# A change to a kernel

A Trainium2 kernel in raw Bass. Each change is traced through the code before it is run; then its result is given, and at the end why.

## The inputs

From the reference program:

~~~python
D_MODEL = 1024
BATCH = 1
SEQ = 256
DEPTH = 2
HEAD_DIM = 64
A_HEADS = 8
A_KV_HEADS = 2
A_WIDTH = A_HEADS * HEAD_DIM
A_KV_WIDTH = A_KV_HEADS * HEAD_DIM
IDX_HEADS = 4
IDX_DIM = 64
IDX_SCALE = (IDX_HEADS * IDX_DIM) ** -0.5
TOPK_MAX = 256
POOL_WINDOWS = (2, 4, 8, 16)
POOL_GROUP = 128
POOL_WIDTH = POOL_GROUP * len(POOL_WINDOWS)
EVEN_MIX_WIDTH = A_WIDTH + POOL_WIDTH
EVEN_IN_COLS = A_WIDTH + 2 * A_KV_WIDTH + IDX_HEADS * IDX_DIM + IDX_DIM + IDX_HEADS + POOL_WIDTH
C_HEADS = 16
C_WIDTH = C_HEADS * HEAD_DIM
D_FF = -(-8 * D_MODEL // (3 * 256)) * 256
N_EVEN = (DEPTH + 1) // 2
N_ODD = DEPTH // 2
Q_BLOCK = 128
EPS = 1e-6
DEPTH_2 = 1
RET_HEADS = 4
RET_DK = 128
RET_DV = 256
RET_CHUNK = 128
ROPE_BASE = 10000.0
MOBA_HEADS = 8
MOBA_DH = 64
MOBA_BLOCK = 256
MOBA_TOPK = 3
MOBA_QBLOCK = 64
FFN_HIDDEN = ((8 * D_MODEL + 3 * 256 - 1) // (3 * 256)) * 256
RET_QK = RET_HEADS * RET_DK
RET_V = RET_HEADS * RET_DV
MOBA_W = MOBA_HEADS * MOBA_DH
RMS_EPS = 1e-6
def setup_inputs(seed=0):
    out = dict(first_inputs(seed))
    for name, value in second_inputs(seed + 1).items():
        if name != "x":
            out[name + "_2"] = value
    return out
def setup_inputs(seed=0):
    import zlib
    import numpy as np
    out = dict(_drawn_inputs(seed))
    spreads = {}
    factors = {'ev_q_norm_g': 5.926,
     'ev_k_norm_g': 5.84,
     'norm1_w_2': 6.104,
     'q_norm_w_2': 8.0,
     'k_norm_w_2': 8.0,
     'norm2_w_2': 5.477}
    for name, (base, spread) in spreads.items():
        noise = np.random.default_rng([zlib.crc32(name.encode()), seed]).standard_normal(out[name].shape)
        drawn = base * np.exp(spread * noise) if base else spread * noise
        out[name] = __import__('jax').numpy.asarray(drawn.astype(out[name].dtype))
    for name, factor in factors.items():
        out[name] = (out[name] * factor).astype(out[name].dtype)
    return out
~~~

## The kernel

This version passes the check below. Parts that the changes do not touch are left out, as marked.

~~~python
from contextlib import ExitStack
import concourse.bass as bass
from concourse import mybir
import numpy as np
F32 = mybir.dt.float32
F32R = mybir.dt.float32r
ALU = mybir.AluOpType
ACT = mybir.ActivationFunctionType
AX_X = mybir.AxisListType.X
P = 128
SEQ = 256
NT = SEQ // P
D = 1024
KD = D // P
HD = 64
FF = 2816
FC = 256
FSTEPS = FF // FC
# ... lines 19 to 32 left out
SETS = SET_A, SET_B, SET_C = (0, 1), (2, 3), (4, 5)
TALL_MID = (2, 3, 4, 5)
TALL_ENDS, TALL_SPLIT = (6, 7, 0, 1), (0, 1, 4, 5)
XT_BANKS = ((6, 7), (2, 3))
# ... lines 37 to 42 stand in the diff
def next_pair(p):
    return PAIRS[PAIRS.index(p) + 1]
def pair_before(p):
    return PAIRS[PAIRS.index(p) - 1]
def ffn_order():
    def of_pair(p, *names):
        return [("P", p, n) if isinstance(n, int) else n for n in names]
    return ([("U", 0, 0), ("U", 0, 1), ("U", 1, 0), ("U", 1, 1), ("D", 0)]
            + of_pair(FIRST_PAIR, 1, 5, 6, 2, 3, 7, ("D", 1), 4)
            + of_pair(SECOND_PAIR, 1, ("D", 3), 5, ("D", 2), 6, 2, 3, ("U", 6, 0), 7, ("U", 6, 1), 4)
            + of_pair(THIRD_PAIR, 1, ("D", 5), 5, ("D", 4), 6, 2, 3, 7, ("D", 6), 4)
            + of_pair(LAST_PAIR, 1, ("D", 8), 5, 6, 2, 3, 7, ("D", 7), 4, ("D", 10), ("D", 9)))
FFN_ORDER = ffn_order()
FFN_UNITS = len(FFN_ORDER)
FFN_AT = {name: i for i, name in enumerate(FFN_ORDER)}
DOWNS = [name[1] for name in FFN_ORDER if name[0] == "D"]
DOWN_SEQ = {c: i for i, c in enumerate(DOWNS)}
CONST_COLS = {}
# ... lines 61 to 97 left out
def program(nc, x, norm_mix_g, norm_ffn_g, ev_w_in, ev_w_out, ev_q_norm_g, ev_k_norm_g, ev_pool_w,
# ... lines 99 to 101 left out
    def wide_src(w, c0, n, k0):
        return [(2 * j, n, w[(k0 + 2 * j) * P:(k0 + 2 * j + 2) * P, c0:c0 + n]) for j in range(2)]
    units = []
    def add_wide(w, c0, n=512):
        at = len(units)
        units.extend([wide_src(w, c0, n, 0), wide_src(w, c0, n, 4)])
        return at
    def add_tall(w, pairs):
        at = len(units)
        for p in pairs:
            units.append([(j, D, w[(2 * p + j) * P:(2 * p + j + 1) * P, :]) for j in range(2)])
        return at
    def add_ffn():
        at = len(units)
        units.extend([None] * FFN_UNITS)
# ... lines 117 to 119 left out
    ki, kvqi = (wide_src(w0, 1024, KI_COLS, k0) for k0 in (0, 4)), (wide_src(w0, 512, 512, k0) for k0 in (0, 4))
# ... lines 121 to 124 left out
    U_EOUT = add_tall(ev_w_out[0], (2, 3, 0, 1))
    U_FFN = [add_ffn()]
    U_QKV = [add_wide(od_w_qkv[0], 1024 * part + 512 * half)
             for part, half in ((0, 0), (1, 0), (0, 1), (1, 1), (2, 0), (2, 1))]
    U_OOUT = add_tall(od_w_out[0], range(4))
# ... lines 130 to 147 left out
    U_MOBA = add_tall(w_moba_out_2[0], range(2))
    U_RET = add_tall(w_ret_out_2[0], range(4))
    U_WO = add_tall(w_o_2[0], range(4))
# ... lines 151 to 164 left out
    with ExitStack() as ctx:
        def sb(name, shape, dt=F32):
            return ctx.enter_context(nc.sbuf_tensor(name, shape, dt))
        def sem(name):
            return ctx.enter_context(nc.semaphore(name))
# ... lines 170 to 172 left out
        xs = sb("xs", [P, NT, D])
# ... lines 174 to 179 left out
        gh = sb("gh", [P, 2, 2, SEQ], F32R)
        gl = sb("gl", [P, 2, 2, SEQ], F32R)
# ... lines 182 to 188 left out
        psum = ctx.enter_context(nc.psum_tensor("psum", [P, 8, 512], F32))
# ... lines 190 to 220 left out
        TALLS = {u: i + 1 for i, u in enumerate((U_EOUT, U_FFN[0], U_OOUT, U_FFN[1], U_MOBA, U_RET, U_WO, U_FFN[2]))}
# ... lines 222 to 278 left out
        gate_a = blocks(take(NT * D), NT)
        m_qT = gate_a[:, 0, :].rearrange("p (j t) -> p j t", j=4)
        m_kT = gate_a[:, 1, :].rearrange("p (j t) -> p j t", j=4)
        gate_b = blocks(take(NT * D), NT)
# ... lines 283 to 285 left out
        r_v = blocks(take(NT * D), NT)
        m_x = arena[:, take.at:take.at + UNIT].rearrange("p (k n) -> p k n", k=KD)
        r_gate = blocks(take(NT * D), NT)
# ... lines 289 to 305 left out
        high_ready, low_ready, unit_used = sem("high_ready"), sem("low_ready"), sem("unit_used")
# ... lines 307 to 311 left out
        x_added = sem("x_added")
        wide_ready = [sem("wide_ready_a"), sem("wide_ready_b"), sem("wide_ready_c")]
        tall_part = sem("tall_part")
# ... lines 315 to 347 left out
        ga_b12_in, ga_t_ready, ga_t3_in = sem("ga_b12_in"), sem("ga_t_ready"), sem("ga_t3_in")
        rope_step, roped = sem("rope_step"), sem("roped")
        ropeT_ready, ropeT_copied = sem("ropeT_ready"), sem("ropeT_copied")
        rscore_ready, decayed, ro_ready = sem("rscore_ready"), sem("decayed"), sem("ro_ready")
        gn_step, gn_var_ready, gn_rstd_ready, gn_done = sem("gn_step"), sem("gn_var_ready"), sem("gn_rstd_ready"), sem("gn_done")
        ret_ready, retT_ready, ret_high, ret_low = sem("ret_ready"), sem("retT_ready"), sem("ret_high"), sem("ret_low")
        b_gated, a_gated = sem("b_gated"), sem("a_gated")
        stored = sem("stored")
        def bank(b, c0=0, c1=512):
            return psum[:, b, c0:c1]
        def t_bank(a, j):
            return M_LB[j % 2][0] if a else PT_BANK
        def pv_out(a, j, rows):
            return psum[rows, t_bank(a, j):t_bank(a, j) + NT, TRI:512]
        def probs_of(a, j):
# ... lines 363 to 378 left out
        wide_chunks += [(u, c % 2 if c < 3 else 0, [QKV_READS[c]]) for c, u in enumerate(U_QKV)]
# ... lines 380 to 382 left out
        wide_chunks += [(u, c % 2, [P2_READS[c]]) for c, u in enumerate(U_P2) if not 0 <= c - P2_PAIR < 2]
# ... lines 384 to 390 left out
        def chunk_done(eng, unit, t):
            if t:
                eng.wait_ge(unit_used, unit + 2)
            else:
                s = chunk_set(unit)
                before = sum(1 for u, ss, _ in wide_chunks if ss == s and u < unit)
                steps = (len(PLAIN) - 1) * sum(1 for u in U_FFN if u < unit) if s == 0 else 0
                eng.wait_ge(wide_ready[s], before + steps + 1)
        def step_done(eng, f, c, t):
            if t:
                eng.wait_ge(unit_used, U_FFN[f] + FFN_AT["U", c, 1] + 1)
            else:
                ss = step_set(c)
                before = sum(1 for u, s, _ in wide_chunks if s == ss and u < U_FFN[f])
# ... lines 405 to 409 left out
        def down_seq(f, c):
            return FSTEPS * f + DOWN_SEQ[c]
# ... lines 412 to 428 left out
            return (f_half, f_C21[:, 0:FC]) if c in PAIRS else (f_C12[:, 0:FC], f_C22[:, 0:FC])
        def landed_count(n):
            m = RING_AT[n]
# ... lines 432 to 437 stand in the diff
        PV_MID = {10: (0, 1), 11: (2, 3), 12: (4, 5), 14: (6, 7)}
        A_T_BANK = 6
        MOBA_L = {6: (0, 1), 11: (2, 3)}
# ... lines 441 to 451 left out
        def _(sp):
            def ring_slot_free(n):
                m = RING_AT[n]
                if m >= RING:
                    sp.wait_ge(low_ready, RING_UNITS[m - RING] + 1)
                return m % RING
            def load(n):
                r = ring_slot_free(n)
                for k0, cols, src in units[n]:
                    rows = src.shape[0] // P
                    dst = raw[:, r, k0 * cols:(k0 + rows) * cols].rearrange("p (k c) -> p k c", k=rows)
                    done = first_half_in[HALVED.index(n)] if n in HALVED and k0 == 0 else landed[r]
                    sp.dma_start(dst, src.rearrange("(k p) c -> p k c", p=P)).then_inc(done, 16)
            def up_quarter(f, dst, c, second, done):
                dst = dst.rearrange("p (k c) -> p k c", k=4)
                for j in range(2):
                    src = FFN_W[f][j][second * 4 * P:(second + 1) * 4 * P, c * FC:(c + 1) * FC]
                    sp.dma_start(dst[:, :, j * FC:(j + 1) * FC], src.rearrange("(k p) c -> p k c", p=P)).then_inc(done, 16)
            def load_up(f, c, second):
                r = ring_slot_free(U_FFN[f] + FFN_AT["U", c, second])
                up_quarter(f, raw[:, r, :], c, second, landed[r])
            def load_down(f, c):
                r = ring_slot_free(U_FFN[f] + FFN_AT["D", c])
                for j in range(2):
                    sp.dma_start(raw[:, r, j * D:(j + 1) * D], FFN_W[f][2][c * FC + j * P:c * FC + (j + 1) * P, :]
                                 ).then_inc(landed[r], 16)
            def load_ffn(f):
                n0 = U_FFN[f]
                p = FIRST_PAIR
                def low_is_made(*unit):
                    sp.wait_ge(low_ready, n0 + FFN_AT[unit] + 1)
# ... lines 483 to 491 left out
                def load_x21(p):
                    low_is_made("P", pair_before(p), 2)
                    sp.wait_ge(t_ready, sums_made(f, pair_before(p), 4))
# ... lines 495 to 498 left out
                sp.wait_ge(low_ready, ARENA_FREE[f])
# ... lines 500 to 529 left out
            ARENA_FREE = (U_EOUT + 5, U_FFN[1] + 1, U_WO + 3)
            for t, q in FIRST_ORDER:
                sp.dma_start(xs[:, t, q * 512:(q + 1) * 512], x[0, t * P:(t + 1) * P, q * 512:(q + 1) * 512]
                             ).then_inc(x_in[t][q], 16)
            def load_consts(first, last, done):
                c0, c1 = CONST_COLS[first][0], sum(CONST_COLS[last])
                sp.dma_start(cst[:, c0:c1], consts[:, c0:c1]).then_inc(done, 16)
# ... lines 537 to 547 left out
            while n < N_UNITS:
                if n in ga_block_read:
                    sp.wait_ge(ga_t_ready, ga_block_read[n])
                if n == U_GA[1]:
                    sp.wait_ge(logits_ready, 8)
                    dst = GA_X12.rearrange("p (k c) -> p k c", k=4)
                    for k0, cols, src in wide_src(W2, GA_COLS[1], 512, 0):
                        sp.dma_start(dst[:, k0:k0 + 2, :], src.rearrange("(k p) c -> p k c", p=P)).then_inc(ga_b12_in, 16)
                if not in_ring(n) and n in U_GA.values():
                    n += 1
                elif n in U_FFN:
                    load_ffn(U_FFN.index(n))
                    n += FFN_UNITS
# ... lines 561 to 571 stand in the diff
                if m == 1:
                    pool.wait_ge(first_gain_T, 1)
                else:
                    pool.wait_ge(xn_ready, 4 * (k_before[m] - 1))
# ... lines 576 to 579 left out
            def row_rstd(k, e):
                for t in range(NT):
                    i = 2 * k + t
                    pool.wait_ge(sumsq_ready, 2 * e + t + 1)
                    nc.gpsimd.tensor_scalar(msq[:, i:i + 1], sumsq[:, i:i + 1], 1.0 / D, EPS,
                                            ALU.mult, ALU.add).then_inc(msq_ready, 1)
# ... lines 586 to 593 left out
            def load_small():
                with nc.allow_non_contiguous_dma(reason="gains of a head: one element per partition"):
                    for i, g in enumerate((ev_q_norm_g, ev_k_norm_g, q_norm_w_2, k_norm_w_2)):
# ... lines 597 to 601 left out
            def split_low(n):
                pool.wait_ge(high_ready, n + 1)
                pool.wait_ge(low_ready, n)
                nc.gpsimd.tensor_tensor(low[:, n % RING, :], raw[:, n % RING, :], high[:, n % RING, :].bitcast(F32), ALU.subtract
                                        ).then_inc(low_ready, 1)
            def weight_sums(f):
                for p in PAIRS:
                    pool.wait_ge(t_ready, sums_made(f, p, 1))
                    block = b12_block(p).rearrange("p (k c) -> p k c", k=4)
                    for j in range(2):
                        src = FFN_W[f][j][4 * P:D, (p + 1) * FC:(p + 2) * FC]
                        pool.dma_start(block[:, :, j * FC:(j + 1) * FC], src.rearrange("(k p) c -> p k c", p=P), accum_op=ALU.add
# ... lines 614 to 621 left out
            split_low(U_Q + 1)
            pool.wait_ge(topk_step, TOPK_SCORED)
            split_low(U_EOUT)
# ... lines 625 to 637 left out
            for k0, cols, src in wide_src(W2, GA_COLS[1], 512, 4):
                pool.dma_start(dst[:, k0:k0 + 2, :], src.rearrange("(k p) c -> p k c", p=P), accum_op=ALU.add).then_inc(ga_t3_in, 16)
            for t in range(NT):
                pool.wait_ge(gn_var_ready, t + 1)
                nc.gpsimd.tensor_scalar(gn_var[:, t, :], gn_mv[:, t, :, 1], 1.0, GN_EPS,
                                        ALU.mult, ALU.add).then_inc(gn_step, 1)
# ... lines 644 to 649 left out
        def _(act):
            def split_high(n):
# ... lines 652 to 656 left out
                if n >= RING:
                    act.wait_ge(unit_used, n - RING + 1)
                nc.scalar.activation(high[:, n % RING, 0:cols], raw[:, r, 0:cols], ACT.Copy).then_inc(high_ready, 1)
            def block_high(n, src):
                act.wait_ge(unit_used, n - RING + 1)
                nc.scalar.activation(high[:, n % RING, :], src, ACT.Copy).then_inc(high_ready, 1)
            def split_high_halves(n):
                i, r = HALVED.index(n), n % RING
                act.wait_ge(first_half_in[i], 16)
                if n >= RING:
                    act.wait_ge(unit_used, n - RING + 1)
# ... lines 668 to 681 left out
            def row_squares(k, e, t):
                if e:
                    act.wait_ge(x_added, 4 * (e - 1) + 2 * t + 2)
# ... lines 685 to 725 left out
            def softmax_out(a, j):
                act.wait_ge(pv_ready, 4 * a + j + 1)
                nc.scalar.activation(blocks(mh[:, j, :], NT), pv_out(a, j, slice(None)), ACT.Copy).then_inc(pv_high, 1)
# ... lines 729 to 734 left out
            def ffn(f):
                n0 = U_FFN[f]
# ... lines 737 to 743 left out
                def hiddenT(c):
                    s = DOWN_SEQ[c]
                    act.wait_ge(hiddenT_ready, down_seq(f, c) + 1)
                    if s >= 2:
                        act.wait_ge(unit_used, n0 + FFN_AT["D", DOWNS[s - 2]] + 1)
                    nc.scalar.activation(gh[:, s % 2], bank(6).rearrange("p (k n) -> p k n", k=2), ACT.Copy).then_inc(gh_ready, 1)
# ... lines 750 to 753 left out
                def pair_product_done(p, i):
                    act.wait_ge(unit_used, n0 + FFN_AT["P", p, i] + 1)
# ... lines 756 to 776 left out
                def copy_u2(p):
                    act.wait_ge(u2_ready, pairs_done(f, p))
                    nc.scalar.activation(f_C12, bank(7), ACT.Copy).then_inc(u2_copied, 1)
# ... lines 780 to 814 left out
                copy_u2(2)
# ... lines 816 to 834 left out
                copy_u2(4)
# ... lines 836 to 850 left out
                high_t(7, 6)
                high_b21(7)
                fifth_copy(7)
                first_scaled(7)
# ... lines 855 to 862 stand in the diff
                high_b11(9)
                silu_of(7, f_C22, c22_ready)
                down(8)
                hiddenT(8)
# ... lines 867 to 874 left out
                copy_u2(9)
# ... lines 876 to 886 left out
                split_high(n0 + FFN_UNITS)
                split_high(n0 + FFN_UNITS + 1)
# ... lines 889 to 910 left out
            act.wait_ge(unit_used, 3)
# ... lines 912 to 1029 left out
            def ga_done(i):
                act.wait_ge(unit_used, U_GA[i] + 1)
# ... lines 1032 to 1034 left out
            for j in range(2 * len(U_P2)):
                c, last = divmod(j, 2)
# ... lines 1037 to 1073 left out
                if last:
# ... lines 1075 to 1102 left out
                if j == 3:
                    act.wait_ge(mx_step, 8)
                    nc.scalar.activation(mh[:, 4:8, :], m_x[:, 0:4, :], ACT.Copy).then_inc(mx_high, 1)
                    nc.scalar.activation(gh[:].rearrange("p a b n -> p (a b) n"), m_x[:, 4:8, :], ACT.Copy).then_inc(mx_high, 1)
# ... lines 1107 to 1128 left out
                split_high(n + 3)
            x_high(5, None, mh)
            for n in range(U_WO, U_FFN[2]):
                split_high(n + 2)
# ... lines 1133 to 1138 stand in the diff
                if n >= N_UNITS:
                    return
                cols = sum(s.shape[0] // P * c for _, c, s in units[n]) if units[n] else UNIT
                dve.wait_ge(high_ready, n + 1)
                nc.vector.tensor_tensor(low[:, n % RING, 0:cols], raw[:, RING_AT[n] % RING, 0:cols],
                                        high[:, n % RING, 0:cols].bitcast(F32), ALU.subtract).then_inc(low_ready, 1)
# ... lines 1145 to 1156 left out
            def split_low_quarter(n, i):
                dve.wait_ge(high_ready, n + 1)
                c = slice(i * UNIT // 4, (i + 1) * UNIT // 4)
# ... lines 1160 to 1163 left out
            def half(h):
                return slice(h * 512, (h + 1) * 512)
            def x_low(k, t, q, hi=xh, lo=xl):
                dve.wait_ge(xh_ready, nth(k, t, q))
                s = (slice(None), slice(4 * q, 4 * q + 4), slice(t * P, (t + 1) * P))
                nc.vector.tensor_tensor(lo[s], bank(XT_BANKS[t][q]).rearrange("p (k n) -> p k n", k=4),
                                        hi[s].bitcast(F32), ALU.subtract).then_inc(xl_ready, 1)
            def x_parts(k, add, scale, hi=xh, lo=xl, amid={}):
                for h in range(2):
                    add(0, h)
                    scale(0, h)
                add(1, 0)
                scale(1, 0)
                x_low(k, 0, 0, hi, lo)
                add(1, 1)
                scale(1, 1)
                for t, q in ((1, 0), (0, 1), (1, 1)):
                    if (t, q) in amid:
                        split_low(amid[t, q])
                    x_low(k, t, q, hi, lo)
            def tall_done(unit, end, t, h):
                if t and h:
                    dve.wait_ge(unit_used, end)
                else:
                    dve.wait_ge(tall_part, 3 * (TALLS[unit] - 1) + 2 * t + h + 1)
            def residual(unit, end, banks):
                def add(t, h):
                    tall_done(unit, end, t, h)
                    nc.vector.tensor_tensor(xs[:, t, half(h)], bank(banks[2 * t + h]), xs[:, t, half(h)], ALU.add
                                            ).then_inc(x_added, 1)
                return add
            def gained(k, e):
                def scale(t, h):
                    dve.wait_ge(x_added, 4 * (e - 1) + 2 * t + h + 1)
                    dve.wait_ge(gains_in, 16 * e)
                    nc.vector.tensor_tensor(xn[:, t, half(h)], xs[:, t, half(h)], gains[:, half(h)], ALU.mult).then_inc(xn_ready, 1)
                return scale
            def head_sums(events, heads):
                for e in events:
                    dve.wait_ge(head_sq, e + 1)
                    sq = (e_sq if e < 4 else m_sq)[:, e % 2, 0:heads * HD]
                    nc.vector.tensor_reduce(head_ss[:, e, 0:heads], sq.rearrange("p (h d) -> p h d", h=heads),
                                            AX_X, ALU.add).then_inc(head_sum, 1)
                    dve.wait_ge(head_sum, e + 1)
                    nc.vector.tensor_scalar(head_ms[:, e, 0:heads], head_ss[:, e, 0:heads], 1.0 / HD, EPS,
                                            ALU.mult, ALU.add).then_inc(head_ms_ready, 1)
# ... lines 1210 to 1212 left out
            def softmax_max(a, h, lb):
# ... lines 1214 to 1217 left out
                if a:
                    if h >= 4:
                        dve.wait_ge(probsT_ready, 8 + h - 3)
                    for t, (c0, c1) in enumerate(((0, P), (P, TRI))):
                        nc.vector.tensor_tensor_reduce(probs_of(a, h // 2)[:, b, c0:c1], bank(lb[b], c0, c1), causal[:, c0:c1],
# ... lines 1223 to 1246 left out
            def ffn(f):
                n0 = U_FFN[f]
# ... lines 1249 to 1268 left out
                def pair_product_done(p, i):
                    dve.wait_ge(unit_used, n0 + FFN_AT["P", p, i] + 1)
                def low_done(p, i):
                    dve.wait_ge(low_ready, n0 + FFN_AT["P", p, i] + 1)
# ... lines 1273 to 1278 left out
                def t2(p):
# ... lines 1280 to 1285 left out
                    nc.vector.tensor_tensor(XT2, X22, t1_block(p), ALU.add).then_inc(t_ready, 1)
# ... lines 1287 to 1304 left out
                def u2(p):
                    pair_product_done(p, 6)
                    dve.wait_ge(s1_ready, pairs_done(f, p))
                    nc.vector.tensor_tensor(bank(7), bank(7), f_s1, ALU.add).then_inc(u2_ready, 1)
                def c12(p):
                    pair_product_done(p, 3)
                    dve.wait_ge(u2_copied, pairs_done(f, p))
                    nc.vector.tensor_tensor(f_C12, bank(1), f_C12, ALU.add).then_inc(c12_ready, 1)
                def c22(p):
                    pair_product_done(p, 7)
                    dve.wait_ge(s5_ready, pairs_done(f, p))
                    nc.vector.tensor_tensor(f_C22, bank(7), f_C22, ALU.add).then_inc(c22_ready, 1)
# ... lines 1317 to 1496 left out
            def topk_mask(t):
# ... lines 1498 to 1500 left out
                nc.vector.scalar_tensor_tensor(out=selbias[:, cols], in0=hit, scalar=MASKED, in1=mask, op0=ALU.add, op1=ALU.add
# ... lines 1502 to 1522 left out
            split_low(U_EOUT + 1)
# ... lines 1524 to 1536 left out
            split_low(U_EOUT + 3)
            softmax_out(0, 3)
            split_low(U_EOUT + 4)
            x_parts(1, residual(U_EOUT, U_FFN[0], TALL_MID), gained(1, 1), amid={(1, 1): U_EOUT + 5})
            split_low(U_FFN[0] + 2)
            add = ffn(0)
            x_parts(2, add, gained(2, 2), amid={(1, 1): U_QKV[0] + 1})
            split_low(U_QKV[0] + 2)
            def stick_weights(p):
# ... lines 1546 to 1550 left out
                for e in range(2):
                    for c0, c1 in ((0, P), (P, TRI)):
                        stay = o_stay[:, e, c0 + 1:c1][:, ::-1]
                        nc.vector.tensor_tensor_scan(o_later[:, e, c0:c1 - 1][:, ::-1], stay, hold[:, c0 + 1:c1][:, ::-1], 1.0,
# ... lines 1555 to 1575 left out
            def qk_scale(half, f):
                unit = U_QKV[2 * half + f]
                dst = (o_qT, o_kT)[f][:, half].rearrange("p (m j) t -> p m j t", m=2)
                dve.wait_ge(rbc_copied, 1)
                for m in range(2):
                    chunk_done(dve, unit, m)
                    nc.vector.tensor_tensor(dst[:, m], bank(SETS[chunk_set(unit)][m]).rearrange("p (j t) -> p j t", j=2),
                                            o_rstd.unsqueeze(1).to_broadcast([P, 2, SEQ]), ALU.mult).then_inc(qk_scaled, 1)
# ... lines 1584 to 1594 stand in the diff
            add = ffn(1)
            x_parts(4, add, gained(4, 4), amid={(1, 1): U_P2[0] + 1})
            split_low(U_P2[0] + 2)
            dve.wait_ge(rstd_ready, 10)
# ... lines 1599 to 1618 left out
            def mx_lows():
# ... lines 1620 to 1622 left out
                nc.vector.tensor_tensor(gl[:].rearrange("p a b n -> p (a b) n"), m_x[:, 4:8, :],
                                        gh[:].rearrange("p a b n -> p (a b) n").bitcast(F32), ALU.subtract).then_inc(mx_low, 1)
# ... lines 1625 to 1629 left out
            def ga_done(i):
                dve.wait_ge(unit_used, U_GA[i] + 1)
# ... lines 1632 to 1640 left out
            for j in range(2 * len(U_P2)):
                c, last = divmod(j, 2)
                if j == 18:
# ... lines 1644 to 1646 left out
                    split_low(U_GA[2])
                    split_low(U_GA[3])
# ... lines 1649 to 1653 left out
                if j == 19:
                    ga_done(6)
                    dve.wait_ge(s1_ready, gate_pairs_done(0))
                    nc.vector.tensor_tensor(bank(GA_C2), bank(GA_C2), ga_s1, ALU.add).then_inc(u2_ready, 1)
                    block_low(U_GA[7], GA_X12)
                    continue
                if j == 20:
                    ga_done(3)
                    dve.wait_ge(u2_copied, gate_pairs_done(0))
                    nc.vector.scalar_tensor_tensor(out=ga_C12, in0=bank(GA_C12), scalar=r1, in1=ga_C12, op0=ALU.mult, op1=ALU.add
                                                   ).then_inc(c12_ready, 1)
                    block_low(U_GA[4], GA_XT2)
                    split_low(p2_unit(22))
                    continue
                if j == 21:
                    ga_done(7)
                    dve.wait_ge(s5_ready, gate_pairs_done(0))
                    nc.vector.scalar_tensor_tensor(out=ga_C22, in0=bank(GA_C2), scalar=r1, in1=ga_C22, op0=ALU.mult, op1=ALU.add
                                                   ).then_inc(c22_ready, 1)
                    split_low(p2_unit(23))
                    retention_stats()
                    split_low(p2_unit(24))
# ... lines 1676 to 1680 left out
                if j == 16:
                    b22 = ga_raw(3)
                    dve.wait_ge(ga_t_ready, 1)
                    nc.vector.tensor_tensor(GA_XT2, b22, GA_XT1, ALU.add).then_inc(ga_t_ready, 1)
# ... lines 1685 to 1694 left out
                if last and c in (3, 4):
# ... lines 1696 to 1698 left out
                    for t in range(NT):
# ... lines 1700 to 1712 left out
                        nc.vector.tensor_tensor(r_tok[:, t, c - 3, :], r_tok[:, t, c - 3, :], r_half[:, t, :], ALU.add).then_inc(roped, 1)
# ... lines 1714 to 1719 left out
                else:
                    split_low(p2_unit(j) + 3)
                if last and c < 2:
# ... lines 1723 to 1728 left out
                if j == 22:
                    dve.wait_ge(rg_ready, 4)
                    for t in range(NT):
                        dve.wait_ge(gn_rstd_ready, t + 1)
                        for h in range(RET_HEADS):
                            s = slice(h * RET_DV, (h + 1) * RET_DV)
# ... lines 1735 to 1739 left out
            for t in range(NT):
                for q in range(2):
                    dve.wait_ge(ret_high, 2 * t + q + 1)
                    s = (slice(None), slice(4 * q, 4 * q + 4), slice(t * P, (t + 1) * P))
                    nc.vector.tensor_tensor(xl[s], bank(2 + 2 * t + q).rearrange("p (k n) -> p k n", k=4),
                                            xh[s].bitcast(F32), ALU.subtract).then_inc(ret_low, 1)
            split_low(U_MOBA + 3)
            split_low(U_MOBA + 4)
# ... lines 1748 to 1753 left out
            for n in range(U_RET, U_WO - 2):
                split_low(n + 3)
            def gate(t, h):
                tall_done(U_RET, U_WO, t, h)
                nc.vector.tensor_tensor(gate_a[:, t, half(h)], bank(TALL_MID[2 * t + h]), gate_a[:, t, half(h)], ALU.mult
                                        ).then_inc(a_gated, 1)
            def mix(t, h):
# ... lines 1761 to 1763 left out
                nc.vector.tensor_tensor(xn[:, t, half(h)], gate_a[:, t, half(h)], gate_b[:, t, half(h)], ALU.add
                                        ).then_inc(xn_ready, 1)
            x_parts(5, gate, mix, mh, ml, amid={(1, 1): U_WO + 1})
            for n in range(U_WO, U_FFN[2] - 1):
                split_low(n + 2)
# ... lines 1769 to 1777 stand in the diff
                wh, wl = slot_tile(high, n, k, cols)[:, c0:c1], slot_tile(low, n, k, cols)[:, c0:c1]
                nc.tensor.matmul(out, sh, wh, start=start, stop=False, skip_group_check=True)
                nc.tensor.matmul(out, sh, wl, start=False, stop=False, skip_group_check=True)
                return nc.tensor.matmul(out, sl, wh, start=False, stop=stop, skip_group_check=True)
            def with_high(out, n, k, cols, sh, sl, c0, c1, start):
                wh = slot_tile(high, n, k, cols)[:, c0:c1]
                nc.tensor.matmul(out, sh, wh, start=start, stop=False, skip_group_check=True)
                nc.tensor.matmul(out, sl, wh, start=False, stop=False, skip_group_check=True)
            def with_low(out, n, k, cols, sh, c0, c1, stop):
                return nc.tensor.matmul(out, sh, slot_tile(low, n, k, cols)[:, c0:c1], start=False, stop=stop, skip_group_check=True)
            def wait_x(k, t, q):
                pe.wait_ge(xl_ready, nth_low(k, t, q))
            def wide_unit(n, second, banks, cols, done, xk=None, mid=None, free=(), bank_free=None):
                halved = n in HALVED
                def x_tile(kk, t):
                    return slice(None), kk, slice(t * P, (t + 1) * P)
                def high_products(t):
# ... lines 1795 to 1798 left out
                    if xk is not None:
                        wait_x(xk, t, second)
# ... lines 1801 to 1805 left out
                    for k in range(4):
                        kk = 4 * second + k
# ... lines 1808 to 1810 left out
                        with_high(bank(banks[t], 0, cols), n, k, cols, xh[s], xl[s], 0, cols, kk == 0)
                    if mid and t == 0:
                        mid()
                def low_products(t):
# ... lines 1815 to 1819 left out
                    for k in range(4):
                        kk = 4 * second + k
                        if halved and t == 0 and k == 2:
                            pe.wait_ge(low_ready, n + 1)
                        ins = with_low(bank(banks[t], 0, cols), n, k, cols, xh[x_tile(kk, t)], 0, cols, kk == KD - 1)
                    if second and t == 0:
# ... lines 1826 to 1828 left out
                if second:
# ... lines 1830 to 1834 left out
                low_products(1).then_inc(unit_used, 1)
            def wide(unit, second, cols=512, xk=None, mid=None):
                s = chunk_set(unit)
                wide_unit(FIRST_KVQI if unit + second == U_KVQI else unit + second, second, SETS[s], cols, wide_ready[s], xk=xk, mid=mid,
                          free=() if second else reads_before(unit))
            def tall_quarter(n, k0, t, k, start):
                s = (slice(None), k0 + k, slice(t * P, (t + 1) * P))
# ... lines 1842 to 1848 stand in the diff
                    for t, k, h in order:
                        if xk is not None and (k, h) == (0, 0):
                            wait_x(xk, t, k0 // 4)
                        s = (slice(None), k0 + k, slice(t * P, (t + 1) * P))
                        with_high(bank(banks[2 * t + h]), n, k, D, sh[s], sl[s], h * 512, (h + 1) * 512, start and k == 0)
                        if mid and (t, k, h) == (0, 1, 1):
                            mid()
                    pe.wait_ge(low_ready, n + 1)
                    for t, k, h in order:
                        s = (slice(None), k0 + k, slice(t * P, (t + 1) * P))
                        ins = with_low(bank(banks[2 * t + h]), n, k, D, sh[s], h * 512, (h + 1) * 512, False)
                    ins.then_inc(unit_used, 1)
                    return
                pe.wait_ge(low_ready, n + 1)
                order = [(k, h) for h in range(2) for k in range(2)]
# ... lines 1864 to 1869 stand in the diff
                                             start and k == 0, k == 1)
                        if k == 1 and (t, h) != (1, 1):
                            ins.then_inc(tall_part, 1)
                            if late and (t, h) == (1, 0):
                                late()
                    if mid and t == 0:
                        mid()
                ins.then_inc(unit_used, 1)
            def transposes(dst_bank, srcs, done):
                for j, src in enumerate(srcs):
# ... lines 1880 to 1885 left out
            XT_LATE, XT_BEFORE, XT_MID = ((0, 0), (0, 1)), ((1, 0),), ((1, 1),)
            def softmax_logits(lb, qT, kT, masked):
                for t, (c0, c1) in ((1, (P, TRI)), (0, (0, P))):
                    for e in range(2):
                        rows = slice(e * HD, (e + 1) * HD)
                        ins = nc.tensor.matmul(bank(lb[e], c0, c1), qT[rows, t * P:(t + 1) * P], kT[rows, 0:c1 - c0], start=t == 1,
# ... lines 1892 to 1904 left out
            def softmax_pv(a, j, v):
                pe.wait_ge(probsT_copied, 8 * a + 2 * j + 2)
                for q, b, i in ((0, 0, 0), (1, 0, 1), (1, 1, 2)):
                    for e in range(2):
                        dst = pv_out(a, j, slice(e * HD, (e + 1) * HD))[:, q, :]
# ... lines 1910 to 1912 left out
            def ffn(f, xk, late=None):
                n0 = U_FFN[f]
# ... lines 1915 to 1921 left out
                    if down_seq(f, c):
                        pe.wait_ge(gl_ready, down_seq(f, c))
                    rows = hidden_of(c)
                    transposes(6, [rows[t][:, k * P:(k + 1) * P] for k in range(2) for t in range(NT)], hiddenT_ready)
# ... lines 1926 to 1932 stand in the diff
                    for k in range(4):
                        with_high(out, n, k, 512, *tile(k), 0, 512, start and k == 0)
                    pe.wait_ge(low_ready, n + 1)
                    for k in range(4):
                        ins = with_low(out, n, k, 512, tile(k)[0], 0, 512, stop and k == 3)
                    ins.then_inc(unit_used, 1)
                def x_tile(t, q):
                    def tile(k):
                        s = (slice(None), 4 * q + k, slice(t * P, (t + 1) * P))
                        return xh[s], xl[s]
                    return tile
                def sum_tile(i):
                    t, q = {1: (1, 1), 2: (0, 0), 3: (1, 0), 4: (0, 1)}[i]
                    def tile(k):
                        s = (slice(None), 4 * q + k, slice(t * P, (t + 1) * P))
# ... lines 1948 to 1988 left out
                def second_pair(p):
# ... lines 1990 to 1995 left out
                    wide_unit(n0 + FFN_AT["U", 6, 0], 0, SET_A, 512, wide_ready[0],
                              bank_free=((pair_hidden, 4 * pair_seq(f, p) + 1), (c12_ready, pairs_done(f, p))))
                    product_7(p)
                    wide_unit(n0 + FFN_AT["U", 6, 1], 1, SET_A, 512, wide_ready[0])
# ... lines 2000 to 2051 left out
            def index_unit(second):
# ... lines 2053 to 2062 left out
                ins.then_inc(unit_used, 1)
# ... lines 2064 to 2141 left out
            tall_quarter(E0, 4, 1, 1, True).then_inc(unit_used, 1)
# ... lines 2143 to 2155 left out
            tall_quarter(E1, 6, 1, 1, False).then_inc(unit_used, 1)
# ... lines 2157 to 2166 left out
            tall_quarter(E2, 0, 1, 1, False).then_inc(unit_used, 1)
# ... lines 2168 to 2181 left out
            def turned_unit(unit, second, mid):
# ... lines 2183 to 2219 left out
                low_products(1).then_inc(unit_used, 1)
# ... lines 2221 to 2269 left out
            for u in range(16):
# ... lines 2271 to 2278 left out
                def mid():
# ... lines 2280 to 2302 left out
            def ga_product(i, out, sh, sl, start, stop):
# ... lines 2304 to 2310 left out
                ins.then_inc(unit_used, 1)
# ... lines 2312 to 2340 left out
            for j in range(2 * len(U_P2)):
                c, second = divmod(j, 2)
                def mid():
# ... lines 2344 to 2349 left out
                elif c > P2_PAIR:
                    banks = SETS[c % 2]
# ... lines 2352 to 2398 left out
            for p in range(2):
                tall_unit(U_MOBA + p, mh, ml, 2 * p, TALL_ENDS, p == 0, p == 1,
                          mid=(lambda: pe.wait_ge(gates_ready, 8)) if p == 0 else None)
# ... lines 2402 to 2409 left out
            for p in range(4):
                tall_unit(U_WO + p, mh, ml, 2 * p, TALL_SPLIT, p == 0, p == 3, mid=(lambda: xT(5, XT_MID)) if p == 0 else None,
                          xk=5, late=lambda: xT(6, XT_LATE))
# ... lines 2413 to 2432 left out
~~~

## The check

Each version is built for the chip and then run in the instruction-level simulator with its race detector on. The run must end, and the outputs must be finite and agree with the reference within bounds. A version can fail by a data race, a semaphore race, a deadlock, NaN or inf, wrong values, a read of memory that it has not written, or a refusal by the build. The simulator fills memory that was never written with NaN and refuses most reads of bytes that still belong to an earlier tile. The race detector takes semaphore waits and drains, with what follows from them, as order. Queue order serves between TensorE's matmuls and transposes, except in the row-tile case below; on another engine it does not order a compute instruction's write after an earlier compute instruction's read, whatever the distance. It also counts as data races, when nothing orders them, two engines on one PSUM bank and 32-partition quadrant, reads included; two matmuls from different row tiles of one tiling mode into one bank and quadrant; and two Pool instructions in which different Q7 cores both read or both write the same 16 partitions, the cores being counted from each operand's start partition. A wait on an engine's compute instruction covers its earlier compute instructions. Most reads of SBUF or PSUM bytes last written under another tensor's name are refused, padding included.

## Change 1, to the kernel above

~~~diff
--- before.py
+++ after.py
@@ -37,6 +37,7 @@
 E_LB, M_LB = (0, 1), ((4, 5), (6, 7))
 KW_BANK, KW_T_BANK = 4, 5
 PT_BANK = 6
+LAST_COLS = 256
 PAIRS = FIRST_PAIR, SECOND_PAIR, THIRD_PAIR, LAST_PAIR = (2, 4, 7, 9)
 PLAIN = (0, 1, 6)
 DVE_SUMS = (1, 2, 4)
@@ -432,6 +433,7 @@
             return 32 * (m // RING + 1) - 16 * sum(1 for u in HALVED if u <= n and u % RING == m % RING)
         Q_T_BEFORE, Q_T_BANK, RBC_BANK = 3, 4, 6
         SCALED_AT = {4: (0, 1), 6: (1, 0), 8: (1, 1)}
+        LAST_SCALED = max(SCALED_AT)
         Z_BEFORE = {6 + p: (p, p + 1) for p in range(0, 8, 2)}
         WEIGHTS_AT = {6 + p: p for p in range(8)}
         A_T_BEFORE = {7 + p: p for p in range(8)}
@@ -561,11 +563,10 @@
                 else:
                     load(n)
                     n += 1
-            for t in range(NT):
-                for h in range(2):
-                    sp.wait_ge(x_added, 4 * 5 + 2 * t + h + 1)
-                    sp.dma_start(out[0, t * P:(t + 1) * P, h * 512:(h + 1) * 512], xs[:, t, h * 512:(h + 1) * 512]).then_inc(stored, 16)
-            sp.wait_ge(stored, 16 * 2 * NT)
+            for i, (t, c0, c1) in enumerate(((0, 0, 512), (0, 512, D), (1, 0, 512), (1, 512, 512 + LAST_COLS))):
+                sp.wait_ge(x_added, 4 * 5 + i + 1)
+                sp.dma_start(out[0, t * P:(t + 1) * P, c0:c1], xs[:, t, c0:c1]).then_inc(stored, 16)
+            sp.wait_ge(stored, 16 * 5)
         @block.gpsimd
         def _(pool):
             def load_gain(k, m):
@@ -855,8 +856,8 @@
                 high_b22(7)
                 hiddenT(6)
                 high_t(7, 7)
+                copy_u2(7)
                 down(6)
-                copy_u2(7)
                 high_t(7, 4)
                 silu_c11(7)
                 silu_of(7, f_C12, c12_ready)
@@ -1133,6 +1134,8 @@
             x_high(6, 5)
             split_high(U_FFN[2] + 2)
             ffn(2)
+            act.wait_ge(x_added, 4 * 5 + 5)
+            act.dma_start(out[0, P:2 * P, 512 + LAST_COLS:D], xs[:, 1, 512 + LAST_COLS:D]).then_inc(stored, 16)
         @block.vector
         def _(dve):
             def split_low(n):
@@ -1584,11 +1587,13 @@
             for u in range(16):
                 if u in SCALED_AT:
                     qk_scale(*SCALED_AT[u])
+                if u == LAST_SCALED:
+                    split_low(U_QKV[0] + u + 1)
                 if u in WEIGHTS_AT:
                     stick_weights(WEIGHTS_AT[u])
                 for p in PV_MID.get(u, ()):
                     stick_out(p)
-                if 0 < u < 15:
+                if 0 < u < 15 and u + 1 != LAST_SCALED:
                     split_low(U_QKV[0] + u + 2)
             x_parts(3, residual(U_OOUT, U_FFN[1], TALL_SPLIT), gained(3, 3), amid={(1, 1): U_FFN[1] + 1})
             split_low(U_FFN[1] + 2)
@@ -1769,9 +1774,16 @@
             x_parts(6, residual(U_WO, U_FFN[2], TALL_SPLIT), gained(6, 5), amid={(1, 1): U_FFN[2] + 1})
             split_low(U_FFN[2] + 2)
             add = ffn(2)
-            for t in range(NT):
-                for h in range(2):
-                    add(t, h)
+            for t, h in ((0, 0), (0, 1), (1, 0)):
+                add(t, h)
+            for i in range(2):
+                if i:
+                    dve.wait_ge(unit_used, U_FFN[2] + FFN_UNITS)
+                else:
+                    dve.wait_ge(tall_part, 3 * len(TALLS) + 1)
+                c0 = i * LAST_COLS
+                nc.vector.tensor_tensor(xs[:, 1, 512 + c0:512 + c0 + LAST_COLS], bank(TALL_MID[3], c0, c0 + LAST_COLS),
+                                        xs[:, 1, 512 + c0:512 + c0 + LAST_COLS], ALU.add).then_inc(x_added, 1)
         @block.tensor
         def _(pe):
             def three_products(out, n, k, cols, sh, sl, c0, c1, start, stop):
@@ -1842,7 +1854,7 @@
                 for h in range(2):
                     ins = three_products(bank(TALL_MID[2 * t + h]), n, k, D, mh[s], ml[s], h * 512, (h + 1) * 512, start and k == 0, False)
                 return ins
-            def tall_unit(n, sh, sl, k0, banks, start, stop, mid=None, xk=None, late=None):
+            def tall_unit(n, sh, sl, k0, banks, start, stop, mid=None, xk=None, late=None, last=False):
                 if not stop:
                     order = [(t, k, h) for t in range(NT) for k in range(2) for h in range(2)]
                     pe.wait_ge(high_ready, n + 1)
@@ -1864,6 +1876,15 @@
                 for t in range(NT):
                     if xk is not None:
                         wait_x(xk, t, k0 // 4)
+                    if last and t:
+                        for c0, c1 in ((0, 512), (512, 768), (768, D)):
+                            for k in range(2):
+                                s = (slice(None), k0 + k, slice(t * P, (t + 1) * P))
+                                out = bank(banks[2 * t + c0 // 512], c0 % 512, c0 % 512 + c1 - c0)
+                                ins = three_products(out, n, k, D, sh[s], sl[s], c0, c1, False, k == 1)
+                            if c1 < D:
+                                ins.then_inc(tall_part, 1)
+                        break
                     for k, h in order:
                         s = (slice(None), k0 + k, slice(t * P, (t + 1) * P))
                         ins = three_products(bank(banks[2 * t + h]), n, k, D, sh[s], sl[s], h * 512, (h + 1) * 512,
@@ -1926,7 +1947,8 @@
                 def down(c, mid=None, late=None):
                     s = DOWN_SEQ[c]
                     pe.wait_ge(gl_ready, down_seq(f, c) + 1)
-                    tall_unit(n0 + FFN_AT["D", c], gh[:, s % 2], gl[:, s % 2], 0, TALL_MID, s == 0, s == FSTEPS - 1, mid, late=late)
+                    tall_unit(n0 + FFN_AT["D", c], gh[:, s % 2], gl[:, s % 2], 0, TALL_MID, s == 0, s == FSTEPS - 1, mid, late=late,
+                              last=f == len(U_FFN) - 1 and s == FSTEPS - 1)
                 def product(p, i, out, tile, start, stop):
                     n = n0 + FFN_AT["P", p, i]
                     pe.wait_ge(high_ready, n + 1)
~~~

### Trace

1. The hunks, in order.
- `LAST_COLS = 256`: new constant.
- `LAST_SCALED = max(SCALED_AT)`: equals 8.
- SP stores: four DMAs from `xs`, the last narrowed to columns 512:768 of t=1; final wait `stored >= 80`.
- ScalarE in `ffn`: `copy_u2(7)` moves ahead of `down(6)`; touches bank 7, `f_C12`, `u2_ready`, `u2_copied`.
- ScalarE end: waits `x_added >= 25`, then DMAs `xs[:, 1, 768:1024]`, incrementing `stored`.
- VectorE QKV loop: one `split_low` moves from u=7 to u=8, behind `qk_scale`; touches `low_ready`.
- VectorE end: the add for (1, 1) becomes two 256-column adds from `bank(TALL_MID[3])`, waiting on `tall_part` and `unit_used`.
- `tall_unit`: new `last` branch cutting t=1 into three column ranges, with one more `tall_part` increment.
- `down`: `last` is true for f=2, s=`FSTEPS - 1`.

2. `tall_part` counts. `TALLS` has 8 entries and `U_FFN[2]` maps to 8. Each stopping unit adds 3, so the count stands at 21 before the last unit. In that unit t=0 takes the old loop and gives 22 at h=0 and 23 at h=1. For t=1 the ranges give 24 after (0, 512) and 25 after (512, 768). After (768, D) `c1 < D` is false; the `break` leads to `ins.then_inc(unit_used, 1)`. Assuming `ffn` returns a `residual` add over `TALL_MID` (that line is left out), `tall_done` waits `3 * 7 + 2t + h + 1` = 22, 23, 24. The new wait is `3 * len(TALLS) + 1` = 25. All increments come from TensorE, and the Trainium skill, "TensorE: Matmul & The Clock Gate", states that matmuls start and end in program order. Every value therefore has one producer, and all waits can be met.

3. What the `break` skips. It leaves out `late()` at (1, 0) and nothing else, since `mid` runs at t=0. Whether a `late` is passed for f=2 sits in left-out lines; no further `x_parts` follows `ffn(2)` on VectorE in the printed code.

4. Where the new matmuls land. `TALL_MID = (2, 3, 4, 5)`, t=1.
- (0, 512): `banks[2]` = bank 4, columns 0:512.
- (512, 768): `banks[3]` = bank 5, columns 0:256.
- (768, 1024): `banks[2 + 768 // 512]` = bank 5, columns 256:512.
All use `start` False. `FSTEPS` is 11, so s=10 is not the first unit, and the bits were set by the s=0 matmuls over the full 512 columns. The pieces accumulate as before, with weight columns c0:c1 matching the output width. The values are right.

5. The first narrow add, i=0. VectorE waits `tall_part >= 25` and reads `bank(5, 0, 256)` on all 128 partitions. Does anything keep TensorE off bank 5 during that read? Value 25 comes from the last matmul of range (512, 768). Directly behind it TensorE issues range (768, D): two k steps of three products, six matmuls writing bank 5, columns 256:512, all 128 partitions. The `last` branch holds no `pe.wait_ge` between the ranges, and `three_products` as printed holds three matmuls only, so TensorE never waits on `x_added` >= 24. In the other direction the read waits only for 25, which fires before those six matmuls; `unit_used` is waited at i=1 only. The columns are disjoint, but the Trainium skill, "PSUM — Partial Sum Buffer", states that two engines on one bank and quadrant collide even at different addresses, and the check counts this as a data race. The VectorE read of bank 5 and six TensorE writes into bank 5 are unordered on every schedule.

6. The neighbours of that add. The add for (1, 0) reads bank 4 after 24 while TensorE writes bank 5: different banks. The add at i=1 waits `unit_used >= U_FFN[2] + FFN_UNITS`, reached by the last matmul, and reads columns 256:512 after all writes. Both adds have one PSUM input and write disjoint fp32 columns of `xs`, which is legal for VectorE.

7. Stores. `x_added` stands at 20 after five residual rounds; the final adds give 21, 22, 23 for (0,0), (0,1), (1,0), 24 for columns 512:768 and 25 for 768:1024. SP waits 21 to 24 for its four ranges in the same order; ScalarE waits 25 for its range. The five ranges cover `out` once. `stored` receives 5 × 16 = 80 and the only wait is for the full 80, which needs all five DMAs. A plain fp32 copy from the ScalarE queue is a hardware-generated DMA and legal.

8. The moved `split_low`. Old loop: u=1..14 split units +3..+16. New loop: u=6 splits +8; u=7 has `u + 1 == 8` and skips; u=8 runs `qk_scale(1, 1)`, then `split_low(U_QKV[0] + 9)`, then +10 at the end; u=14 splits +16. The order of `low_ready` increments is unchanged. Can the delay deadlock? `qk_scale(1, 1)` waits on `U_QKV[3]`, which is units +6 and +7; for m=1 `chunk_done` waits `unit_used >= U_QKV[0] + 8`, needing lows +6 and +7, made at u=4 and u=5. It does not need +9. At u=7 `stick_weights(1)` never had +9 ahead of it. `stick_weights(2)` at u=8 still follows +9. The wait chain closes on `chunk_done`.

9. The moved `copy_u2(7)`. It waits `u2_ready` from `u2(7)`, which waits for product ("P", 7, 6) and `s1_ready`. In `FFN_ORDER` the third pair runs 1, D5, 5, D4, 6, 2, 3, 7, D6, 4, so product 6 precedes unit D6 and cannot depend on ScalarE's `down(6)`. The write of `f_C12` and the read of bank 7 now lack whatever waits `down(6)` holds. The body of ScalarE's `down`, and VectorE's order of `u2(7)`, are left out, so this hunk gives no finding from printed lines. `c12` still waits `u2_copied` before reading `f_C12`.

10. Weighing. Steps 2, 4, 6, 7 and 8 show no fault, step 2 on its assumption about a left-out line; steps 3 and 9 depend on left-out lines and show no fault in what is printed. Step 5 is certain on every schedule: `tall_part >= 25` releases the VectorE read of bank 5 while the (768, D) matmuls into the same bank and quadrants have no order against it. The forecast is a data race, reported as a PSUM bank conflict on bank 5 at the end of the last FFN.

Verdict before the run: it fails with a data race (chance of passing: 4 in 100).

### Result

The version failed with a data race.

~~~text
PsumBankConflict: PSUM bank conflict (core 0): DVE READ(psum) and the earlier PE WRITE(psum) both use PSUM bank 5, partitions 0-31, and nothing orders them: the earlier instruction is PE instruction #4513 and engine DVE is only synchronized with PE instructions through #4507.
Prior Instruction I-9179 :  PE Matmult out=[dt.float32@psum_set+2816:[[4096, 128], [1, 256]]] in=[dt.float32r@high_set+1792:[[6144, 128], [1, 256]], dt.float32r@gl_set+384:[[1024, 128], [1, 128]]] start_tensor_calc=False stop_tensor_calc=True tile_size=(128, 128) tile_position=(0, 0)  update:S[unit_used]++1
Current Instruction I-3819 : DVE TensorTensor wait:S[tall_part]>=25 out=[dt.float32@xs_set+1536:[[2048, 128], [1, 256]]] in=[dt.float32@psum_set+2560:[[4096, 128], [1, 256]], dt.float32@xs_set+1536:[[2048, 128], [1, 256]]] op=AluOpType.add  update:S[x_added]++1
~~~

## Trying a fix

Step 5 found it: the DVE read released by `tall_part>=25` covers PE only through #4507, while #4513, the `unit_used` matmul, writes bank 5. Here the read is made to follow that matmul; a TensorE wait on `x_added` would stall the matmuls instead, so VectorE's wait changes.

~~~diff
--- before.py
+++ after.py
@@ -1778,8 +1778,5 @@
                 add(t, h)
             for i in range(2):
-                if i:
-                    dve.wait_ge(unit_used, U_FFN[2] + FFN_UNITS)
-                else:
-                    dve.wait_ge(tall_part, 3 * len(TALLS) + 1)
+                dve.wait_ge(unit_used, U_FFN[2] + FFN_UNITS)
                 c0 = i * LAST_COLS
                 nc.vector.tensor_tensor(xs[:, 1, 512 + c0:512 + c0 + LAST_COLS], bank(TALL_MID[3], c0, c0 + LAST_COLS),
~~~

Both narrow adds now start after the last matmul, so no TensorE write into bank 5 is left unordered against them. `x_added` still reaches 24 and 25 and `stored` 80, and no new wait closes a cycle. The unread 25th `tall_part` increment is harmless. The remaining risk is a fault hidden behind this one, above all the moved `copy_u2(7)`, though the run came as far as the last FFN without a report on it. Chance of passing: 93 in 100.

The patched version passed the check.

The run confirms that waiting for the last matmul's `unit_used` removes the conflict on bank 5; the patched version was not run on a chip. The patch cures the fault and keeps the split adds and stores, but gives up overlapping the first narrow add with the (768, D) matmuls. Nothing printed waits for `tall_part` at 25 any more. The moved `split_low` and `copy_u2(7)` were not tested alone.

## Why change 1 failed

The deciding rule, that two engines may not use one bank and quadrant at once, comes from the check and from the Trainium skill, "PSUM — Partial Sum Buffer", which agree. Before the change, `tall_done` made the add for (1, 1) wait on `unit_used`, if `ffn(2)` returns a `residual` add; the line that returns it is left out.

A chip would be harmed when the accesses overlap (not run): that skill page states that disjoint columns of one bank still collide, raising `PSUM_COLLISION` and corrupting reads.

The trace in hindsight. The forecast was right, and step 5, which decided it, holds. Step 2 assumed from left-out lines that `ffn` returns a `residual` add, and counted 3 for each stopping unit; the message, which places the wait at 25 six matmuls before the last, agrees with that count. Steps 3 and 9 rested on left-out lines; the patched version keeps the `break`, the moved `copy_u2(7)` and the moved `split_low`, so those doubts close for the check only. The trace named no second fault, and the run of the patched version showed none.

To carry over. When a matmul output is split into column ranges so that another engine can read one range early, compute the PSUM bank of each range and check that no matmul issued after the signalling one writes that bank and quadrant without waiting for the read. Disjoint columns give no protection.
